# A change to a kernel

A Trainium2 kernel in Tile. Each change is traced through the code before it is run; then its result is given, and at the end why.

## The inputs

From the reference program:

~~~python
D_MODEL = 1024
BATCH = 1
SEQ = 512
DEPTH = 1
CHUNK = 64
EPS = 1e-6
A_HEADS = 8
A_DK = 128
A_DV = 256
CONV_W = 4
B_HEADS = 4
B_DK = 256
B_DV = 512
ROPE_BASE = 10000.0
D_FF = 4 * D_MODEL
A_QK = A_HEADS * A_DK
A_V = A_HEADS * A_DV
B_QK = B_HEADS * B_DK
B_V = B_HEADS * B_DV
IN_SIZES = (A_QK, A_QK, A_V, A_V, A_HEADS, A_HEADS, B_QK, B_QK, B_V, B_V, D_MODEL, D_MODEL)
D_IN = sum(IN_SIZES)
GRID_W = 64
HEAD_DIM = 64
NA_HEADS = 8
NA_KH_MAX = 8
NA_KW = 16
NA_QBLK = 16
NA_BAND = 2 * NA_KW
NA_W = NA_HEADS * HEAD_DIM
GQA_HEADS = 8
GQA_KV_HEADS = 2
GQA_QBLK = 128
ROPE_THETA = 10000.0
GQA_Q_W = GQA_HEADS * HEAD_DIM
GQA_KV_W = GQA_KV_HEADS * HEAD_DIM
MEM_TOKENS = 256
MEM_HEADS = 4
MEM_HEAD_DIM = 128
MEM_W = MEM_HEADS * MEM_HEAD_DIM
N_BRANCH = 3
BRANCH_WIDTH = 512
GATE_W = N_BRANCH * D_MODEL
IN_W = 3 * NA_W + GQA_Q_W + 2 * GQA_KV_W + MEM_W + GATE_W
N_EXPERTS = 16
EC_CAPACITY_FACTOR = 2
D_FF_EXPERT = 1024
LN_EPS = 1e-5
RMS_EPS = 1e-6
NEG_INF = -1e30
def setup_inputs(seed=0):
    out = dict(first_inputs(seed))
    for name, value in second_inputs(seed + 1).items():
        if name != "x":
            out[name + "_2"] = value
    return out
def setup_inputs(seed=0):
    import zlib
    import numpy as np
    out = dict(_drawn_inputs(seed))
    spreads = {}
    factors = {'b_gate_2': 8.0,
     'na_rpb_2': 8.0,
     'gqa_q_gain_2': 8.0,
     'gqa_k_gain_2': 8.0,
     'ln2_b_2': 2.75}
    for name, (base, spread) in spreads.items():
        noise = np.random.default_rng([zlib.crc32(name.encode()), seed]).standard_normal(out[name].shape)
        drawn = base * np.exp(spread * noise) if base else spread * noise
        out[name] = __import__('jax').numpy.asarray(drawn.astype(out[name].dtype))
    for name, factor in factors.items():
        out[name] = (out[name] * factor).astype(out[name].dtype)
    return out
~~~

## The kernel

This version passes the check below. Parts that the changes do not touch are left out, as marked.

~~~python
import math
from contextlib import ExitStack
from itertools import chain, islice as take
import numpy as np
import concourse.bass as bass
import concourse.tile as tile
from concourse import bacc, bass_utils, mybir
F32 = mybir.dt.float32
F32R = mybir.dt.float32r
I32 = mybir.dt.int32
U32 = mybir.dt.uint32
AF = mybir.ActivationFunctionType
OP = mybir.AluOpType
AX = mybir.AxisListType
PSUM = bass.MemoryType.PSUM
P = 128
D = 1024
T = 512
# ... lines 19 to 23 left out
def units_t(w):
    k, n = w.shape
# ... lines 26 to 28 left out
def units_o(w, kb=2):
    k, n = w.shape
# ... lines 31 to 36 left out
def shape_constants():
# ... lines 38 to 45 left out
    for s in (16, 32, 64):
        b = i // s
        lev.append(-((b[:, None] % 2 == 1) & (b[None, :] == b[:, None] - 1)).astype(f))
# ... lines 49 to 51 left out
    for h in range(4):
# ... lines 53 to 56 left out
        ret.append((m / 16.0).astype(f))
# ... lines 58 to 73 left out
def lay_out(a):
    a = {k: np.asarray(v) for k, v in a.items()}
    d = {}
    d["x"] = np.ascontiguousarray(a["x"][0].reshape(4, P, D).transpose(1, 0, 2))
# ... lines 78 to 85 left out
    d["w_brb"] = units_t(a["w_br_b"][0])
    d["w_o"] = units_o(a["w_out"][0])
# ... lines 88 to 102 left out
    d["v_gq"] = units_o(w[:, 1536:2048].reshape(D, 8, 64)[:, pair].reshape(D, 512))
# ... lines 104 to 107 left out
    d["v_mk"] = units_t(wm[:, :512])
# ... lines 109 to 111 left out
    wb = np.stack([wb[0], wb[1].reshape(8, 64, D)[pair].reshape(512, D), wb[2]])
# ... lines 113 to 123 left out
def na_bias(rpb):
# ... lines 125 to 127 left out
    for n, cb in enumerate((0, 1, 3)):
# ... lines 129 to 137 left out
class Builder:
    def __init__(self, tc, d, out, dump=None):
        self.tc, self.nc, self.d, self.out = tc, tc.nc, d, out
        self.dump = dump or (lambda name, ap: None)
    def load(self, pool, name, shape, src=None, eng=None, dtype=F32, tag=None, bufs=None):
        t = pool.tile(shape, dtype, name=name, tag=tag or name, bufs=bufs)
        src = self.d[name] if src is None else src
        dst = t if len(shape) == len(src.shape) else t.rearrange(
            {3: "p a b -> p (a b)", 4: "p a b c -> p (a b c)"}[len(shape)])
        (eng or self.nc.scalar).dma_start(dst, src)
        return t
    def unit(self, src, pool=None, bufs=None, tag=""):
        nc = self.nc
        if pool is not None:
            raw = self.wp.tile([P, 1024], F32, name="raw", tag="raw", bufs=self.RAW)
            nc.sync.dma_start(raw, src)
            hi = pool.tile([P, 1024], F32R, name="rhi", tag="rhi" + tag, bufs=bufs)
            lo = pool.tile([P, 1024], F32R, name="rlo", tag="rlo" + tag, bufs=bufs)
            self.split(hi, lo, raw)
            return hi, lo
        n = src.shape[1]
        raw = self.wp.tile([P, n], F32, name="raw", tag="raw", bufs=self.RAW)
        nc.sync.dma_start(raw, src)
        hi = self.wp.tile([P, n], F32R, name="whi", tag="whi", bufs=self.SPL)
        nc.scalar.copy(hi, raw)
        lo = self.wp.tile([P, n], F32R, name="wlo", tag="wlo", bufs=self.SPL)
        self.units += 1
        (nc.vector if self.units > self.SPL else nc.gpsimd).tensor_tensor(lo, raw, hi.bitcast(F32), OP.subtract)
        return hi, lo
    def mm3(self, ps, a, b, start, stop):
        mm = self.nc.tensor.matmul
        mm(ps, a[0], b[0], start=start, stop=False)
        mm(ps, a[0], b[1], start=False, stop=False)
        mm(ps, a[1], b[0], start=False, stop=stop)
# ... lines 172 to 174 left out
    def proj_t(self, srcs, x, n=T):
        ps = self.pp.tile([P, T], F32, name="mm", tag="mm")[:, :n]
        for g, src in enumerate(srcs):
            hi, lo = self.unit(src)
            for k in range(8):
                s = slice(k * P, k * P + P)
                self.mm3(ps, (hi[:, s], lo[:, s]), self.blk(x, g * 8 + k), g == 0 and k == 0,
                         g == len(srcs) - 1 and k == 7)
        return ps
# ... lines 184 to 186 left out
    def proj_o(self, srcs, x, k0=0, kb=2, nt=4, last=True):
        n = 1024 // kb
        ps = [self.pp.tile([P, T], F32, name="mm", tag="mm")[:, :n] for _ in range(nt)]
        for g, src in enumerate(srcs):
            hi, lo = self.unit(src)
            for tb in range(nt):
                for k in range(kb):
                    s = slice(k * n, k * n + n)
                    kk = k0 + g * kb + k
                    self.mm3(ps[tb], self.tok(x, kk, tb), (hi[:, s], lo[:, s]),
                             g == 0 and k == 0, g == len(srcs) - 1 and k == kb - 1)
        return ps
    def rsqrt(self, src, n):
# ... lines 200 to 204 left out
        v.tensor_scalar(i0, src.bitcast(I32), 1, None, op0=OP.logical_shift_right)
        v.tensor_scalar(y.bitcast(I32), i0, -1.0, float(0x5F3759DF), op0=OP.mult, op1=OP.add)
        if n == 1:
            half = self.sm.tile([P, 1], F32, name="rsh", tag="rsh")
            v.tensor_scalar(half, src, -0.5, None, op0=OP.mult)
        for _ in range(3):
            if n == 1:
                v.scalar_tensor_tensor(a, y, half, y, op0=OP.mult, op1=OP.mult)
            else:
                v.tensor_tensor(a, y, y, OP.mult)
                v.scalar_tensor_tensor(a, a, -0.5, src, op0=OP.mult, op1=OP.mult)
            v.scalar_tensor_tensor(y, a, 1.5, y, op0=OP.add, op1=OP.mult)
        return y
    def split(self, hi, lo, full):
        self.nc.scalar.copy(hi, full)
        self.nc.vector.tensor_tensor(lo, full, hi.bitcast(F32), OP.subtract)
# ... lines 221 to 223 left out
        for tb in range(4):
# ... lines 225 to 228 left out
    def layer1(self):
        tc, nc, d = self.tc, self.nc, self.d
        v, act, pe = nc.vector, nc.scalar, nc.tensor
        brb = ExitStack()
        with tc.tile_pool(name="l1c", bufs=1, reuse_waits="tile") as cp:
            xn = cp.tile([P, 8, T], F32R, name="xnhi"), cp.tile([P, 8, T], F32R, name="xnlo")
            with tc.tile_pool(name="xin", bufs=1, side="right", reuse_waits="tile") as xp:
                x = [self.load(xp, "x%d" % tb, [P, D], d["x"][:, tb], eng=nc.sync)
                     for tb in range(4)]
                pre = self.row(xp, 7, nc.gpsimd)
                wbd = self.load(cp, "w_bd", [P, 8, 16], eng=nc.sync)
                self.wbh = [cp.tile([P, 8, 16], F32R, name="wb" + c) for c in "hl"]
# ... lines 241 to 245 left out
                for tb in (0, 2):
                    v.tensor_scalar(ss[tb // 2], ss[tb // 2], 1.0 / D, EPS, op0=OP.mult, op1=OP.add)
# ... lines 248 to 250 left out
                for tb in range(4):
                    self.rows_to_cols(x[tb], tb, xn)
                self.split(*self.wbh, wbd)
            ncols = self.load(cp, "n_cols", [P, 18])
            self.dump("xnhi", xn[0].bitcast(F32))
            oa_d = self.dp.tile([P, 16, T], F32, name="oa_d")
            gate_d = self.dp.tile([P, 16, T], F32, name="gate_d")
            zb_d = self.dp.tile([P, 16, T], F32, name="zb_d")
            ob_d = self.dp.tile([P, 16, T], F32, name="ob_d")
            ya_d = self.dp.tile([P, 8, T], F32, name="ya_d")
            side = self.side_units(xn, gate_d, zb_d)
            self.rv = {h: cp.tile([P, 4, T], F32, name="rv", tag="rv", bufs=2) for h in range(2)}
            with tc.tile_pool(name="oan", bufs=1, reuse_waits="tile") as op:
                near = self.near(op, 2)
                self.gdn(xn, ncols, oa_d, near, side)
                self.branch_a(xn, oa_d, near, ya_d, take(side, self.SIDE[8]))
            bp = brb.enter_context(tc.tile_pool(name="brb", bufs=1, side="right", reuse_waits="tile"))
# ... lines 268 to 274 stand in the diff
        self.dump("ob", ob_d)
        self.dump("ya", ya_d)
        self.late = ExitStack()
        def late(name):
            return self.late.enter_context(
                tc.tile_pool(name=name, bufs=1, side="right", reuse_waits="tile"))
        with tc.tile_pool(name="l1m", bufs=1, reuse_waits="tile") as cp:
            mg = cp.tile([P, 8, T], F32R, name="mghi"), cp.tile([P, 8, T], F32R, name="mglo")
            def merge_in(i, ps):
                def get(src, tag):
                    t = self.wk.tile([P, T], F32, name=tag, tag=tag, bufs=2)
                    nc.gpsimd.dma_start(t, src)
                    return t
                ga, gb, ya = get(gate_d[:, i], "cy"), get(gate_d[:, 8 + i], "ct"), get(ya_d[:, i], "sd")
                v.scalar_tensor_tensor(ya, ga, 1.0, ya, op0=OP.add, op1=OP.mult)
                v.scalar_tensor_tensor(gb, gb, 1.0, ps, op0=OP.add, op1=OP.mult)
                v.tensor_tensor(ya, ya, gb, OP.add)
                act.activation(mg[0][:, i], ya, AF.Copy, scale=0.5)
# ... lines 293 to 298 stand in the diff
            self.dump("mghi", mg[0].bitcast(F32))
            lp = late("late1")
            x1 = cp.tile([P, 4, D], F32, name="x1")
# ... lines 302 to 308 stand in the diff
            self.mlp(x1, mg)
    def branch_a(self, xn, oa_d, near, ya_d, side):
        w = self.d["w_bra"]
        with self.tc.tile_pool(name="bra", bufs=1, reuse_waits="tile") as bp:
            oa = self.spooled(bp, oa_d, 14, near)
            for _ in side:
                pass
            for i in range(8):
                self.to_dram(ya_d[:, i], self.proj_t([w[i, 0], w[i, 1]], oa))
    def to_dram(self, dst, ps):
# ... lines 319 to 337 stand in the diff
    def put_block(self, dst, i, near, t):
        n = i - (dst.shape[1] - len(near[0]))
        if n < 0:
            self.nc.gpsimd.dma_start(dst[:, i], t)
        else:
            self.split(near[0][n], near[1][n], t)
    def mem_in(self, mem):
        for i in range(2):
            t = self.wp.tile([P, 4, 256], F32, name="raw", tag="raw", bufs=self.RAW)
            self.nc.sync.dma_start(t, self.d["memt"][:, i * 1024:i * 1024 + 1024].rearrange("p (a b) -> p a b", a=4))
            self.split(mem[0][:, 4 * i:4 * i + 4], mem[1][:, 4 * i:4 * i + 4], t)
    def row(self, pool, i, eng=None):
        t = pool.tile([P, D], F32, name="row%d" % i, tag="row%d" % i)
        (eng or self.nc.scalar).dma_start(t, self.d["n_rows"][i:i + 1, :].to_broadcast([P, D]))
        return t
    def sumsq(self, acc, parts):
        nc = self.nc
        s = self.sm.tile([P, len(parts)], F32, name="sq_p", tag="sq_p")
        for i, p in enumerate(parts):
            j = self.wk.tile([P, 1024], F32, name="junk", tag="junk", bufs=1)
            nc.scalar.activation(j[:, :p.shape[1]], p, AF.Square, accum_out=s[:, i:i + 1])
        if len(parts) == 2:
            nc.vector.tensor_tensor(acc, s[:, 0:1], s[:, 1:2], OP.add)
            return acc
        return s
    def rstd(self, parts, n, eps):
        nc = self.nc
        s = self.sm.tile([P, 1], F32, name="rst", tag="rst")
        s = self.sumsq(s, parts)
        nc.vector.tensor_scalar(s, s, 1.0 / n, eps, op0=OP.mult, op1=OP.add)
        return self.rsqrt(s, 1)
    def rows_to_cols(self, x, tb, dst):
        nc = self.nc
        ts = slice(tb * P, tb * P + P)
        for b in range(0, 8, 4):
            ps = self.pp.tile([P, T], F32, name="tp", tag="g").rearrange("p (b c) -> p b c", b=4)
            for j in range(4):
                nc.tensor.transpose(ps[:, j], x[:, (b + j) * P:(b + j) * P + P], self.ident)
            nc.scalar.copy(dst[0][:, b:b + 4, ts], ps)
# ... lines 377 to 383 stand in the diff
        for kk in range(m):
            if mid and kk == m // 2:
                mid()
            hi, lo = units[kk // 2]
# ... lines 388 to 398 stand in the diff
            for tb in range(4):
                nc.scalar.dma_start(x1[:, tb], d["x"][:, tb])
            turn = []
            for tb in range(4):
                mid = turn.pop(0) if len(turn) == 2 else None
                ps = [self.out_tb(w[c], mg, tb, None if c else mid) for c in range(2)]
                r = self.rstd(ps, float(D), EPS)
                for c in range(2):
                    s = slice(c * T, c * T + T)
                    t = self.wk.tile([P, T], F32, name="sd", tag="sd", bufs=2)
                    v.scalar_tensor_tensor(t, ps[c], r, post[:, s], op0=OP.mult, op1=OP.mult)
                    v.tensor_tensor(x1[:, tb, s], x1[:, tb, s], t, OP.add)
                r = self.rstd([x1[:, tb]], float(D), EPS)
                t = mp.tile([P, D], F32, name="hrow", tag="hrow", bufs=1)
                v.scalar_tensor_tensor(t, x1[:, tb], r, pre, op0=OP.mult, op1=OP.mult)
                turn.append(lambda t=t, tb=tb: self.rows_to_cols(t, tb, mg))
            ps = self.proj_o([d["v_mv"][0, g] for g in range(4)], mem, nt=2)
            turn[0]()
            for i in range(2):
                nc.scalar.copy(self.mv[:, i], ps[i])
            for i in range(self.EARLY):
                nc.scalar.copy(self.mk[:, i], self.proj_t([d["v_mk"][i, 0]], mem, 256))
            turn[1]()
    def mlp(self, x1, hn):
        tc, nc, d = self.tc, self.nc, self.d
        v, act = nc.vector, nc.scalar
        with tc.tile_pool(name="mlp", bufs=1, reuse_waits="tile") as mp:
            ah, al = self.x2t
            acc = mp.tile([P, 4, D], F32, name="acc")
            post = self.row(mp, 1)
            for f in range(4):
                for i in range(8):
                    ps = self.proj_t([d["w_up"][f * 8 + i, 0]], hn)
                    t = self.wk.tile([P, T], F32, name="cy", tag="cy", bufs=2)
                    act.activation(t, ps, AF.Relu)
                    v.tensor_tensor(t, t, ps, OP.mult)
                    self.split(ah[:, i], al[:, i], t)
                if f == 3:
                    mem = [t[:, 0:4].rearrange("p a (two b) -> p (a two) b", two=2) for t in hn]
                    self.mem_in(mem)
                for c in range(2):
                    s = slice(c * T, c * T + T)
                    srcs = [d["w_dn"][c, f * 4 + g] for g in range(4)]
                    if f == 3 and c == 1:
                        w = self.resident(srcs, mp)
                        for tb in range(4):
                            ps = self.out_tb(w, (ah, al), tb)
                            v.tensor_tensor(acc[:, tb, s], acc[:, tb, s], ps, OP.add)
                            r = self.rstd([acc[:, tb]], float(D), EPS)
                            v.scalar_tensor_tensor(acc[:, tb], acc[:, tb], r, post, op0=OP.mult, op1=OP.mult)
                            v.tensor_tensor(x1[:, tb], x1[:, tb], acc[:, tb], OP.add)
                            if tb == 3:
                                for i in range(self.EARLY, 4):
                                    act.copy(self.mk[:, i], self.proj_t([d["v_mk"][i, 0]], mem, 256))
                            self.rows_to_cols(x1[:, tb], tb, self.x2t)
                            nc.gpsimd.dma_start(self.x2_d[tb * P:tb * P + P], x1[:, tb])
                        continue
                    ps = self.proj_o(srcs, (ah, al))
                    for tb in range(4):
                        if f == 0:
                            act.copy(acc[:, tb, s], ps[tb])
                        else:
                            v.tensor_tensor(acc[:, tb, s], acc[:, tb, s], ps[tb], OP.add)
    def retention(self, xn, ncols, ob_d, near, zb_d, side, cp):
        tc, nc, d = self.tc, self.nc, self.d
        with tc.tile_pool(name="ret", bufs=1, reuse_waits="tile") as rp:
            rope = self.load(rp, "rope", [P, 2, T])
            nbh = rp.tile([P, 16], F32, name="nbh")
            nc.vector.tensor_scalar(nbh, ncols[:, 2:18], 0.5, None, op0=OP.mult)
            cur = {}
            for _ in self.ret_proj(0, xn, cur, rp, rope):
                pass
            for h in range(4):
                nxt = {}
                fill = [self.ret_proj(h + 1, xn, nxt, rp, rope)] if h < 3 else []
                if h in (1, 2):
                    self.rv[h + 1] = cp.tile([P, 4, T], F32, name="rv", tag="rv", bufs=2)
                    fill.append(self.ret_v(h + 1, xn))
                fill.append(take(side, self.RSIDE[h]))
                self.merge(self.ret_head(h, cur, ob_d, near, zb_d, rp, nbh), chain(*fill), 2)
                cur = nxt
    def ret_proj(self, h, xn, cur, rp, rope):
# ... lines 481 to 483 left out
        for n, base in (("q", 0), ("k", 8)):
            o = [[rp.tile([P, T], F32R, name="r%s%d%s" % (n, i, c)) for c in "hl"] for i in range(2)]
            cur[n] = o
            p1 = self.proj_t([d["w_qkb"][base + 2 * h, 0]], xn)
            yield
            p2 = self.proj_t([d["w_qkb"][base + 2 * h + 1, 0]], xn)
            for i, (c1, c2, op) in enumerate(((cos, sin, OP.subtract), (sin, cos, OP.add))):
                t = [rp.tile([P, T], F32, name="rt", tag="rt", bufs=4) for _ in range(2)]
# ... lines 492 to 494 left out
                self.split(*o[i], t[0])
            yield
    def ret_v(self, h, xn):
        ps = self.proj_o([self.d["w_vb"][h, g] for g in range(4)], xn)
        for tb in range(4):
            self.nc.scalar.copy(self.rv[h][:, tb], ps[tb])
        yield
    def ret_head(self, h, cur, ob_d, near, zb_d, rp, nbh):
# ... lines 503 to 506 left out
        for b in range(4):
            z = rp.tile([P, T], F32, name="rz", tag="rz", bufs=4)
            nc.gpsimd.dma_start(z, zb_d[:, 4 * h + b])
            zs.append(z)
        dec = rp.tile([P, T], F32, name="dec", tag="dec", bufs=2)
        nc.scalar.dma_start(dec, self.d["ret"][:, h * T:h * T + T])
        vs = [rp.tile([P, 4, T], F32R, name="rv" + c) for c in "hl"]
        for i in range(2):
            self.split(vs[0][:, 2 * i:2 * i + 2], vs[1][:, 2 * i:2 * i + 2], vv[:, 2 * i:2 * i + 2])
        pt = []
        for i in range(4):
# ... lines 518 to 522 left out
            t = rp.tile([P, T], F32, name="rt", tag="rt", bufs=4)
            v.tensor_tensor(t[:, :n], ps[:, :n], dec[:, :n], OP.mult)
            pt.append([rp.tile([P, T], F32R, name="pt%d%s" % (i, c)) for c in "hl"])
            self.split(pt[i][0][:, :n], pt[i][1][:, :n], t[:, :n])
        yield
        o = rp.tile([P, 4, T], F32, name="ro", tag="ro", bufs=1)
        for j in range(4):
            ps = pp.tile([P, T], F32, name="rp", tag="g")
# ... lines 531 to 533 left out
            act.copy(o[:, j], ps)
# ... lines 535 to 539 left out
        for b in range(4):
# ... lines 541 to 545 left out
            self.put_block(ob_d, 4 * h + b, near, t)
            yield
    def side_units(self, xn, gate_d, zb_d):
        nc, d = self.nc, self.d
        for i in range(32):
            ps = self.proj_t([(d["w_gb"] if i < 16 else d["w_gate"])[i % 16, 0]], xn)
# ... lines 552 to 557 left out
    def gdn(self, xn, ncols, oa_d, near, side):
# ... lines 559 to 561 left out
        with tc.tile_pool(name="gdn", bufs=1, reuse_waits="tile") as gp:
# ... lines 563 to 576 left out
            l_d = [self.dp.tile([NT, P * P + P], F32, name="l_d%d" % i) for i in range(2)]
            t_d = [self.dp.tile([NT, P * P + P], F32, name="t_d%d" % i) for i in range(2)]
            for t in t_d:
                nc.gpsimd.dma_start(self.whole(t), zero.rearrange("p (t c) -> p t c", t=NT))
            g_d = self.dp.tile([8, T], F32, name="g_d")
# ... lines 582 to 586 left out
            act.copy(bds, bps)
# ... lines 588 to 618 left out
            act.copy(gts, gt)
# ... lines 620 to 627 left out
            self.dump("beta", beta)
            self.dump("gc", gc)
# ... lines 630 to 634 left out
            for h in range(8):
                nxt = {}
                dense = [self.gdn_z(h, xn, cur, gp)]
                if h < 7:
                    dense.append(self.gdn_proj(h + 1, xn, nxt, gp, cw))
                else:
                    dense += [self.ret_v(i, xn) for i in range(2)]
                dense.append(take(side, self.SIDE[h]))
                self.merge(self.gdn_head(h, cur, oa_d, near, **par), chain(*dense), 2)
# ... lines 644 to 653 left out
    def gdn_proj(self, h, xn, cur, gp, cw):
# ... lines 655 to 658 left out
        for u, dst in ((8 + h, kq[:, 0]), (h, kq[:, 1]), (16 + 2 * h, vv[:, 0]), (17 + 2 * h, vv[:, 1])):
            self.conv_silu(self.proj_t([d["w_qkvz"][u, 0]], xn), cw[:, u], dst)
            yield
    def gdn_z(self, h, xn, cur, gp):
        nc, d = self.nc, self.d
        for e in range(2):
            zp = self.proj_t([d["w_qkvz"][32 + 2 * h + e, 0]], xn)
# ... lines 666 to 669 left out
            cur["zs"].append(zs)
            yield
    def conv_silu(self, ps, cwb, out, bufs=2):
# ... lines 673 to 675 left out
        act.activation(y, ps, AF.Copy, scale=cwb[:, 3:4])
# ... lines 677 to 684 left out
    def gdn_head(self, h, cur, oa_d, near, gp, cw, nah, dmask, lev, eye, ones, beta, gc, egc, egl, ld,
# ... lines 686 to 691 left out
        def tl(name, shape, bufs=1):
            return gp.tile(shape, F32, name=name, tag=name, bufs=bufs)
# ... lines 694 to 702 left out
        for tb in range(NT):
            pe.transpose(kps[:, tb], k[:, tb * P:tb * P + P], ident)
        ss = self.sm.tile([P, 8], F32, name="ss8", tag="ss8")
        for tb in range(NT):
# ... lines 707 to 711 left out
        for tb in range(NT):
# ... lines 713 to 727 left out
        for tb in range(NT):
# ... lines 729 to 733 left out
        for tb in range(NT):
# ... lines 735 to 777 left out
        for tb in range(NT):
            pe.transpose(tps[:, tb], tm[:, tb], ident)
        tt = tl("tt", [P, NT, P], 2)
        act.copy(tt, tps)
        for i in range(3):
# ... lines 783 to 794 left out
            if i < 2:
# ... lines 796 to 799 left out
                act.copy(tm, yp)
            yield
        u = tl("u", [P, NT, 2 * P])
        for tb in range(NT):
# ... lines 804 to 809 left out
        for tb in range(1, NT):
# ... lines 811 to 819 left out
        for tb in range(NT):
# ... lines 821 to 827 left out
            if tb < 3:
# ... lines 829 to 831 left out
                if tb == 0:
                    act.copy(S2, ps2)
# ... lines 834 to 838 left out
            act.copy(on[:, tb], po[:, :256])
# ... lines 840 to 842 left out
        for tb in range(NT):
# ... lines 844 to 850 left out
        for tb in range(NT):
            v.tensor_scalar(on[:, tb], on[:, tb], ss[:, tb:tb + 1], None, op0=OP.mult)
        yield
        for e in range(2):
# ... lines 855 to 860 left out
            self.put_block(oa_d, 2 * h + e, near, oa)
            yield
    def layer2(self):
        tc, nc, d = self.tc, self.nc, self.d
        v = nc.vector
        with tc.tile_pool(name="l2", bufs=1, reuse_waits="tile") as cp:
            y_d = self.dp.tile([P, 12, T], F32, name="y_d")
            gate_d = self.dp.tile([P, 24, T], F32, name="gate2_d")
            bg = self.load(cp, "bgate", [P, 24])
            v.tensor_scalar(bg, bg, 0.5, None, op0=OP.mult)
            gates = self.gates2(self.x2t, gate_d, bg)
            self.ynear = near = self.near(cp, 1)
            self.attention(y_d, gates)
            self.dump("yhi", y_d)
            with tc.tile_pool(name="yt", bufs=1, reuse_waits="tile") as bp:
                yt = self.spooled(bp, y_d, 11, near)
                for _ in gates:
                    pass
                self.late.close()
                self.ew = [self.right("ew1")]
                self.acc = self.right("acc").tile([P, 4, D], F32, name="acc")
                self.x3_d = self.dp.tile([T, D], F32, name="x3_d")
                for tb in range(4):
                    nc.gpsimd.dma_start(self.acc[:, tb], self.x2_d[tb * P:tb * P + P])
                mp = self.late.enter_context(
                    tc.tile_pool(name="mg2", bufs=1, side="right", reuse_waits="tile"))
                mg = tuple(zip(*[[mp.tile([P, 8, P], F32R, name="mg%s%d" % (c, tb)) for c in "hl"]
                                 for tb in range(4)]))
                mg = list(mg[0]), list(mg[1])
                self.merge2(yt, gate_d, mg)
        self.wkp.close()
        with self.late:
            self.mix2(mg)
    def right(self, name):
        return self.keep.enter_context(self.tc.tile_pool(name=name, bufs=1, side="right", reuse_waits="tile"))
    def attention(self, yt, gates):
        tc, nc, d = self.tc, self.nc, self.d
        v, act, pe = nc.vector, nc.scalar, nc.tensor
        x = self.x2t
        with tc.tile_pool(name="att", bufs=1, reuse_waits="tile") as ap:
            self.ap = ap
            cur = {}
            with tc.tile_pool(name="na", bufs=1, reuse_waits="tile") as self.np:
# ... lines 904 to 907 left out
            with tc.tile_pool(name="gqa", bufs=1, reuse_waits="tile") as self.np:
# ... lines 909 to 911 left out
    def na_proj(self, x, cur):
# ... lines 913 to 916 left out
        vd = self.dp.tile([T, T], F32, name="vna_d")
        ps = self.proj_o([d["v_v"][0, g] for g in range(4)], x)
        for tb in range(4):
            t = self.wk.tile([P, T], F32, name="sd", tag="sd", bufs=2)
            nc.scalar.copy(t, ps[tb])
# ... lines 922 to 929 left out
        for j in range(4):
            ps = self.proj_t([d["v_qk"][j, 0]], x).rearrange("p (r c q) -> p c r q", r=8, c=4)
            nc.scalar.activation(q[:, j].rearrange("p (c r q) -> p c r q", r=8, c=4), ps, AF.Copy, scale=0.125)
            yield
            nc.scalar.copy(k[:, j], self.proj_t([d["v_qk"][4 + j, 0]], x))
# ... lines 935 to 941 left out
    def out_rows(self, y_d, blk, ps, view=None):
# ... lines 943 to 946 left out
        nc.scalar.copy(o, ps)
        self.put_block(y_d, blk, self.ynear, t)
    def na_heads(self, j, cur, yt):
# ... lines 950 to 954 left out
        for o in range(2):
            h = 2 * j + o
            rows = slice(o * 64, o * 64 + 64)
# ... lines 958 to 962 left out
            for cb in range(4):
# ... lines 964 to 966 left out
                pe.matmul(ps[:, cb % 2].rearrange("p (r c) -> p r c", r=8),
                          q4[rows, cb * P:cb * P + P], k4[rows, :, band:band + 32],
# ... lines 969 to 979 left out
            for hf in range(2):
# ... lines 981 to 983 left out
                act.copy(pt[:, hf], tp)
            yield
            for cb in range(4):
                for hf in range(2):
                    pe.matmul(pv[rows, cb * P:cb * P + P], cur["nv"][:, cb * 2 + hf, h * 64:h * 64 + 64],
# ... lines 989 to 991 left out
    def gqa_proj(self, x, cur):
# ... lines 993 to 1002 left out
        ps = self.proj_o([d["v_gq"][0, g] for g in range(4)], x)
        for tb in range(4):
            act.copy(raw[:, tb, 0:8], ps[tb].rearrange("p (a b) -> p a b", a=8))
        yield
        ps = self.proj_o([d["v_gkv"][0, g] for g in range(2)], x, kb=4)
        for tb in range(4):
            act.copy(raw[:, tb, 8:10], ps[tb][:, 0:128].rearrange("p (a b) -> p a b", a=2))
            act.copy(vg[:, tb], ps[tb][:, 128:256].rearrange("p (a b) -> p a b", a=2))
        yield
        ms = np_.tile([P, 40], F32, name="gms")
        for tb in range(4):
# ... lines 1014 to 1020 left out
        for tb in range(4):
# ... lines 1022 to 1025 left out
            x1, x2 = t2[:, :, :, 0], t2[:, :, :, 1]
# ... lines 1027 to 1029 left out
            v.tensor_tensor(m[0], x1, c, OP.mult)
            v.tensor_tensor(m[1], x2, s, OP.mult)
            v.tensor_tensor(m[2], x1, s, OP.mult)
            v.tensor_tensor(m[3], x2, c, OP.mult)
            nc.gpsimd.tensor_tensor(x1, m[0], m[1], OP.subtract)
# ... lines 1035 to 1037 left out
            act.copy(qh, t[:, 0:8])
# ... lines 1039 to 1041 left out
            act.copy(k4[:, :, 0], k2)
            v.tensor_tensor(k4[:, :, 1], k2, k4[:, :, 0].bitcast(F32), OP.subtract)
            ts = slice(tb * P, tb * P + P)
            for i in range(3):
# ... lines 1046 to 1049 left out
                act.copy((qt[:, 4 * i:4 * i + 4] if i < 2 else kt)[:, :, ts], tp.rearrange("p (i c) -> p i c", i=4))
            yield
    def gqa_heads(self, j, cur, yt):
# ... lines 1053 to 1055 left out
        for qb in range(4):
            qs = slice(qb * P, qb * P + P)
            for o in range(2):
# ... lines 1059 to 1070 left out
                act.copy(pts[o][:, :, qs], tp.rearrange("p (k c) -> p k c", k=4))
                yield
        pv = pp.tile([P, T], F32, name="gpv", tag="g")
        for kb in range(4):
# ... lines 1075 to 1079 left out
    def qm_proj(self, x, cur):
        q = cur["mq"] = self.np.tile([P, 4, T], F32, name="mq")
        for j in range(4):
            self.nc.scalar.activation(q[:, j], self.proj_t([self.d["v_qm"][j, 0]], x), AF.Copy,
                                      scale=128.0 ** -0.5)
            yield
    def mem_head(self, j, cur, yt):
# ... lines 1087 to 1091 left out
        for hf in range(2):
            ps = pp.tile([P, T], F32, name="ms", tag="g").rearrange("p (a c) -> p a c", a=2)
            for i in range(2):
                qb = 2 * hf + i
                pe.matmul(ps[:, i], cur["mq"][:, j, qb * P:qb * P + P], self.mk[:, j], start=True, stop=True)
# ... lines 1097 to 1105 left out
        for m in range(2):
# ... lines 1107 to 1110 left out
            act.copy(pt, tp)
            pe.matmul(pv, self.mv[:, m, j * P:j * P + P], pt, start=m == 0, stop=m == 1)
        yield
        self.out_rows(yt, 8 + j, pv)
    def gates2(self, x, gate_d, bg):
        nc, d = self.nc, self.d
        for i in [br * 8 + b for b in range(8) for br in range(3)]:
            ps = self.proj_t([d["v_gate"][i, 0]], x)
# ... lines 1119 to 1122 left out
    def merge2(self, yt, gate_d, mg):
        tc, nc, d = self.tc, self.nc, self.d
        v, act = nc.vector, nc.scalar
        for pr in range(4):
            un = [self.unit(d["v_br"][pr, i]) for i in range(3)]
            for o in range(2):
                b = 2 * pr + o
                s = None
                for br in range(3):
                    ps = self.pp.tile([P, T], F32, name="mm", tag="mm")
                    for k in range(4):
                        n = o * 12 + br * 4 + k
                        hi, lo = un[n // 8]
                        c = slice(n % 8 * P, n % 8 * P + P)
                        self.mm3(ps, (hi[:, c], lo[:, c]), self.blk(yt, br * 4 + k),
# ... lines 1138 to 1144 left out
                for tb in range(4):
                    ts = slice(tb * P, tb * P + P)
                    hi, lo = self.tok(mg, b, tb)
                    act.activation(hi, s[:, ts], AF.Copy, scale=0.5)
                    v.scalar_tensor_tensor(lo, s[:, ts], 0.5, hi.bitcast(F32), op0=OP.mult, op1=OP.subtract)
    def mean_rstd(self, st):
        v = self.nc.vector
        n = st.shape[1]
# ... lines 1153 to 1158 left out
    def mix2(self, mg):
# ... lines 1160 to 1163 left out
        with tc.tile_pool(name="mix2", bufs=1, reuse_waits="tile") as mp:
            ps = self.proj_o([d["v_o"][0, i] for i in range(4)], mg)
            w = self.resident([d["v_o"][1, i] for i in range(4)], mp)
            wr, lc = self.load(mp, "w_rt", [P, 8, 16]), self.load(mp, "lncols", [P, 2, 8])
            st = mp.tile([P, 4, 2, 6], F32, name="st")
            lf = mp.tile([P, 4, 16], F32, name="lf")
# ... lines 1170 to 1176 left out
            def logits(tb, h):
# ... lines 1178 to 1181 left out
                xt = mp.tile([P, 4, P], F32, name="x3t", tag="x3t", bufs=3)
                act.copy(xt, tp.rearrange("p (a b) -> p a b", a=4))
# ... lines 1184 to 1194 left out
            def fix(tb):
                r, nb = norm[tb]
                t = mp.tile([P, 16], F32, name="lt", tag="lt", bufs=2)
                v.scalar_tensor_tensor(t, cg, nb, cb, op0=OP.mult, op1=OP.add)
                v.scalar_tensor_tensor(lf[:, tb], lg[tb], r, t, op0=OP.mult, op1=OP.add)
            def rows(tb):
# ... lines 1201 to 1209 left out
            def softmax(i):
                x = lf[:, 2 * i:2 * i + 2]
                nm = mp.tile([P, 2], F32, name="rnm", tag="rnm", bufs=2)
                sums = mp.tile([P, 2], F32, name="rsum", tag="rsum", bufs=2)
# ... lines 1214 to 1223 left out
            def rest(tb):
                logits(tb, 1)
                fix(tb)
                if tb < 2:
                    rows(tb)
# ... lines 1229 to 1232 left out
            for tb in range(4):
                ps = self.out_tb(w, mg, tb, (lambda: rest(tb - 1)) if tb else None)
                if tb == 0:
                    wg, cg, cb = self.router(mp, wr, lc)
# ... lines 1237 to 1239 left out
                if tb == 0:
                    g, b = self.row(mp, 2), self.row(mp, 3)
# ... lines 1242 to 1244 left out
            rows(2)
            rows(3)
    def router(self, mp, wr, lc):
        v, pe = self.nc.vector, self.nc.tensor
        one = mp.tile([P, 1], F32, name="one")
        v.memset(one, 1.0)
        wg, wb = (mp.tile([P, 8, 16], F32, name="w" + c) for c in "gb")
        part = mp.tile([P, 2, 16], F32, name="part")
        for i, t in enumerate((wg, wb)):
            v.tensor_tensor(t, wr, lc[:, i].unsqueeze(2).to_broadcast([P, 8, 16]), OP.mult)
            v.tensor_reduce(part[:, i], t.rearrange("p a b -> p b a"), AX.X, OP.add)
        ps = self.pp.tile([P, T], F32, name="cc", tag="g")
        pe.matmul(ps[:, 0:32], one.to_broadcast([P, P]), part.rearrange("p a b -> p (a b)"), start=True, stop=True)
        c = mp.tile([P, 32], F32, name="cgb")
        v.tensor_copy(c, ps[:, 0:32])
        return wg, c[:, 0:16], c[:, 16:32]
    def slab(self, keep=False):
        pool, i = self.ring.pop(0)
        if not keep:
            self.ring.append((pool, i))
        return pool.tile([P, 2048], F32, name="ew%d" % i, tag="ew%d" % i)
    def expert_weights(self, e):
        nc, d = self.nc, self.d
        wg, wd = [], []
        for k in range(8):
            wg.append(self.slab())
# ... lines 1271 to 1273 left out
        for q in range(4):
            wd.append(self.slab().rearrange("p (two n) -> p two n", two=2))
            src = d["w_ed"][e, q * 256:q * 256 + 256].rearrange("(two p) n -> p two n", two=2)
            if e == NE - 1 and q == 3:
                for i in range(2):
                    nc.sync.dma_start(wd[q][:, i], src[:, i])
            else:
                nc.sync.dma_start(wd[q], src)
        return wg, wd
    def expert_rows(self, xp, pp, gi, pair):
        nc = self.nc
        xs = xp.tile([P, D], F32, name="xs", tag="xs")
# ... lines 1286 to 1288 left out
        for h in range(2):
# ... lines 1290 to 1293 left out
            nc.scalar.copy(xst[:, 4 * h:4 * h + 4], tp.rearrange("p (a b) -> p a b", a=4))
        return xst
    def top_tokens(self, xp, pp, flip, other):
# ... lines 1297 to 1304 left out
        def find(r, src):
            s = slice(r * 8, r * 8 + 8)
            v.max_index(idx[:, s], vals[:, 0, s], src)
# ... lines 1308 to 1318 left out
        ps = pp.tile([P, T], F32, name="rt", tag="tp", bufs=3)
        ps2 = pp.tile([P, T], F32, name="rt", tag="tp", bufs=3)
        late = xp.tile([64, 2, 16], F32, name="late")
# ... lines 1322 to 1324 left out
        v.tensor_copy(late.rearrange("p a b -> p (a b)"), ps2[:64, 64:96])
        for o in range(2):
            rows = slice(o * 64, o * 64 + 64)
            for i in range(2):
                pe.matmul(ps[rows, i * 8:i * 8 + 8], vals[:16, i], self.ident[:16, o:16:2], start=True, stop=True)
        for o in range(2):
            rows = slice(o * 64, o * 64 + 64)
            pe.matmul(ps2[rows, 0:16], flip[:, rows], late[:, :, o::2], start=True, stop=True)
# ... lines 1333 to 1346 left out
        for o in range(2):
            rows = slice(o * 64, o * 64 + 64)
            for i in range(2):
                pe.matmul(ps[rows, 16 + i * 16:32 + i * 16], vals[:16, i], self.ident[:16, :16], start=True, stop=True)
        pe.matmul(ps2[:, 16:48], flip, late.rearrange("p a b -> p (a b)"), start=True, stop=True)
        merged(idf, 16, 16)
        v.tensor_tensor(gate, ps[:, 16:32], rv[:, 16:32], OP.max)
        for o in range(2):
            rows = slice(o * 64, o * 64 + 64)
            v.tensor_scalar(si[rows], idf[rows, 15:16], 2.0, float(o), op0=OP.mult, op1=OP.add)
        return gate, idf, gi, si
    def experts(self):
# ... lines 1359 to 1361 left out
        with ExitStack() as pools:
            def pool(name, **kw):
                return pools.enter_context(tc.tile_pool(name=name, bufs=1, reuse_waits="tile", **kw))
            w2, sp, w3, xp, w5, w6 = (pool(n) for n in ("ew2", "exs", "ew3", "ex", "ew5", "ew6"))
            w4 = pool("ew4", side="right")
            pp = pools.enter_context(tc.tile_pool(name="ps4", bufs=1, space=PSUM))
# ... lines 1368 to 1375 left out
            for e in range(NE):
                oh = xp.tile([P, T], F32 if e == NE - 1 else F32R, name="oh", tag="oh")
                v.tensor_scalar(oh, iota, idf[:, e:e + 1], None, op0=OP.is_equal)
                wg, wd = ws.pop(0)
                if 0 < e < NE - 1:
                    ws.append(self.expert_weights(e + 1))
# ... lines 1382 to 1394 left out
                if e % 2 and e < NE - 1:
                    xsts.append(self.expert_rows(xp, pp, gi, (e + 1) // 2))
                if e == NE - 6:
                    rows = self.final_weights()
# ... lines 1399 to 1401 left out
                if e == NE - 3:
                    g2, b2 = self.spread(pp, *rows)
# ... lines 1404 to 1410 left out
                act.copy(at, tp.rearrange("p (a b) -> p a b", a=4))
# ... lines 1412 to 1433 left out
    def final_weights(self):
        gb = self.slab(True)
        rows = gb[:4, 3 * T:]
        self.nc.gpsimd.dma_start(rows, self.d["n_rows"][4:6].rearrange("a (b c) -> (a b) c", b=2))
        return gb, rows
    def spread(self, pp, gb, rows):
        nc = self.nc
        for i in range(4):
            ps = pp.tile([P, T], F32, name="tp", tag="tp", bufs=3)
            nc.tensor.matmul(ps, self.ident[:4, i:i + 1].to_broadcast([4, P]), rows, start=True, stop=True)
            nc.scalar.copy(gb[:, i * T:i * T + T], ps)
        return gb[:, :D], gb[:, D:]
    def final_rows(self, xp, pp, oh, g, b, sp):
# ... lines 1447 to 1451 left out
        ps = bank()
        for tb in range(4):
            pe.transpose(ps[:, tb * 64:tb * 64 + 64], oh[:64, tb * P:tb * P + P], self.ident[:64, :64])
        half = sp[:, :D].rearrange("p (a b) -> p a b", a=2)
        oht = sp[:, D + T:D + T + 256].rearrange("p (a b) -> p a b", a=4)
        act.copy(oht.rearrange("p a b -> p (a b)"), ps[:, :256])
# ... lines 1458 to 1462 left out
        for i, row in enumerate((g, b)):
            nc.gpsimd.tensor_copy(half[:64, i], row[:64, :T])
            nc.gpsimd.tensor_copy(half[64:, i], row[64:, T:])
        st = xp.tile([P, 4, 2, 6], F32, name="fst")
        for tb in range(4):
# ... lines 1468 to 1473 left out
        for tb in range(4):
            if tb % 2 == 0:
                fin.append(self.slab(True).rearrange("p (a b) -> p a b", a=2))
# ... lines 1477 to 1481 left out
    def last_rows(self, xp, pp, dn, gate, si, pm, half, fin, own):
        nc = self.nc
        v, act, pe = nc.vector, nc.scalar, nc.tensor
        for tb in range(4):
            nc.sync.dma_start(self.out[tb * P:tb * P + P], fin[tb // 2][:, tb % 2])
        z = xp.tile([P, T], F32, name="z", tag="sg")
        act.copy(z, own)
# ... lines 1489 to 1494 left out
        v.bn_aggr(ag, st)
        ps = pp.tile([P, T], F32, name="tp", tag="tp", bufs=3)
        pe.matmul(ps[:, 0:2], pm[:, 0], ag, start=True, stop=True)
        pe.matmul(ps[:, 2:3], pm[:, 1], ag[:, 0:1], start=True, stop=True)
        q = xp.tile([P, 4], F32, name="zq")
        v.tensor_copy(q[:, 0:3], ps[:, 0:3])
        v.scalar_tensor_tensor(q[:, 3:4], q[:, 2:3], q[:, 2:3], q[:, 1:2], op0=OP.mult, op1=OP.add)
        v.tensor_scalar(q[:, 3:4], q[:, 3:4], LN_EPS, None, op0=OP.add)
        t = xp.tile([P, T], F32, name="zt", tag="oh")
        act.activation(t, half[:, 0], AF.Copy, scale=q[:, 0:1])
        nc.gpsimd.tensor_tensor(zg, zg, t, OP.subtract)
        r = self.rsqrt(q[:, 3:4], 1)
        v.scalar_tensor_tensor(z, zg, r, half[:, 1], op0=OP.mult, op1=OP.add)
        nc.gpsimd.indirect_dma_start(
            self.out.rearrange("t (two e) -> (t two) e", two=2),
            bass.IndirectOffsetOnAxis(ap=si[:, 0:1], axis=0), z, None)
    def build(self):
        tc, nc = self.tc, self.nc
        self.RAW, self.SPL = 3, 3
        self.EARLY = 1
        self.RING = 5, 3, 4, 4, 4, 1
        self.units = 0
        self.SIDE = (3, 3, 3, 2, 3, 2, 2, 2, 3)
        self.RSIDE = (2, 0, 0, 3)
        self.GATES = 5, 16
        with tc.tile_pool(name="const", bufs=1) as cp, \
                tc.tile_pool(name="small", bufs=4) as self.sm, \
                tc.tile_pool(name="dram", bufs=1, space=bass.MemoryType.DRAM) as self.dp, \
                ExitStack() as self.keep:
            self.rt = cp
            self.ident = self.load(cp, "ident", [P, P])
            self.dense()
            self.experts()
    def dense(self):
        tc = self.tc
        with tc.tile_pool(name="psd", bufs=4, space=PSUM) as self.pp, \
                tc.tile_pool(name="wts", bufs=1, reuse_waits="tile") as self.wp, \
                ExitStack() as self.wkp:
            self.wk = self.wkp.enter_context(tc.tile_pool(name="work", bufs=1, reuse_waits="tile"))
            self.layer1()
            with self.late:
                self.dump("x2", self.x2_d)
                self.layer2()
                self.dump("x3", self.x3_d)
def build(arrays, dump=None):
    nc = bacc.Bacc("TRN2", target_bir_lowering=False, num_devices=1)
    d = {k: nc.dram_tensor(k, a.shape, mybir.dt.from_np(a.dtype), kind="ExternalInput").ap()
         for k, a in arrays.items()}
    out = nc.dram_tensor("out", (T, D), F32, kind="ExternalOutput").ap()
    with tile.TileContext(nc) as tc:
        b = Builder(tc, d, out, dump(nc) if dump else None)
        b.build()
    return nc
def kernel(**inputs):
# ... lines 1549 to 1551 left out
    return r.results[0]["out"].reshape(1, T, D)
~~~

## The check

Each version is built for the chip and then run in the instruction-level simulator with its race detector on. The run must end, and the outputs must be finite and agree with the reference within bounds. A version can fail by a data race, a semaphore race, a deadlock, NaN or inf, wrong values, a read of memory that it has not written, or a refusal by the build. The simulator fills memory that was never written with NaN and refuses most reads of bytes that still belong to an earlier tile. Tile gives a tile its slot at its first write; tiles of one tag take their slots in the order in which the code first writes them, while other ready work may be reordered; a deadlock over slots is found when the kernel is built.

## Change 1, to the kernel above

~~~diff
--- before.py
+++ after.py
@@ -268,7 +268,7 @@
             near = self.near(bp, 4)
             self.retention(xn, ncols, ob_d, near, zb_d, side, cp)
             ob = self.spooled(brb.enter_context(
-                tc.tile_pool(name="brb2", bufs=1, side="right", reuse_waits="tile")), ob_d, 12, near)
+                tc.tile_pool(name="brb2", bufs=1, side="right", reuse_waits="tile")), ob_d, 12, near, side="right")
             for _ in side:
                 pass
         self.dump("oa", oa_d)
@@ -293,6 +293,7 @@
                 v.scalar_tensor_tensor(mg[1][:, i], ya, 0.5, mg[0][:, i].bitcast(F32),
                                        op0=OP.mult, op1=OP.subtract)
             rows = self.row(cp, 0), self.row(cp, 6)
+            ahead = self.resident([d["w_o"][0, g] for g in range(2)], cp, "a")
             with brb:
                 for i in range(8):
                     merge_in(i, self.proj_t([d["w_brb"][i, 0], d["w_brb"][i, 1]], ob))
@@ -302,7 +303,7 @@
             self.x2_d = self.dp.tile([T, D], F32, name="x2_d")
             self.mk = lp.tile([P, 4, 256], F32, name="mk")
             self.mv = lp.tile([P, 2, T], F32, name="mv")
-            self.mix1(mg, x1, rows)
+            self.mix1(mg, x1, rows, ahead)
             self.dump("x1", x1)
             lp = late("late2")
             self.x2t = lp.tile([P, 8, T], F32R, name="x2hi"), lp.tile([P, 8, T], F32R, name="x2lo")
@@ -319,19 +320,20 @@
         t = self.wk.tile([P, T], F32, name="sd", tag="sd", bufs=2)
         self.nc.scalar.copy(t, ps)
         self.nc.gpsimd.dma_start(dst, t)
-    def spooled(self, pool, src, n, near=((), ())):
+    def spooled(self, pool, src, n, near=((), ()), **kw):
         nc = self.nc
         out = [], []
         tiles = [[pool.tile([P, min(2, n - i), T], F32R, name="sp%s%d" % (c, i)) for c in "hl"]
                  for i in range(0, n, 2)]
-        for i, (hi, lo) in enumerate(tiles):
-            m = hi.shape[1]
-            t = pool.tile([P, 2, T], F32, name="spraw", tag="spraw", bufs=3)[:, :m]
-            nc.gpsimd.dma_start(t, src[:, 2 * i:2 * i + m])
-            self.split(hi, lo, t)
-            for j in range(m):
-                out[0].append(hi[:, j])
-                out[1].append(lo[:, j])
+        with self.tc.tile_pool(name="spr", bufs=3, reuse_waits="tile", **kw) as rp:
+            for i, (hi, lo) in enumerate(tiles):
+                m = hi.shape[1]
+                t = rp.tile([P, 2, T], F32, name="spraw", tag="spraw")[:, :m]
+                nc.gpsimd.dma_start(t, src[:, 2 * i:2 * i + m])
+                self.split(hi, lo, t)
+                for j in range(m):
+                    out[0].append(hi[:, j])
+                    out[1].append(lo[:, j])
         return [a + list(b) for a, b in zip(out, near)]
     def near(self, pool, n):
         return [[pool.tile([P, T], F32R, name="near%s%d" % (c, i)) for i in range(n)] for c in "hl"]
@@ -377,7 +379,7 @@
             nc.vector.tensor_tensor(dst[1][:, b:b + 4, ts], ps, dst[0][:, b:b + 4, ts].bitcast(F32),
                                     OP.subtract)
     def resident(self, srcs, pool, tag=""):
-        return [self.unit(s, pool, len(srcs), tag) for s in srcs]
+        return [self.unit(s, pool, 2, "%s%d" % (tag, i // 2)) for i, s in enumerate(srcs)]
     def out_tb(self, units, x, tb, mid=None):
         ps = self.pp.tile([P, T], F32, name="mm", tag="mm")
         m = 2 * len(units)
@@ -388,11 +390,12 @@
             s = slice(kk % 2 * 512, kk % 2 * 512 + 512)
             self.mm3(ps, self.tok(x, kk, tb), (hi[:, s], lo[:, s]), kk == 0, kk == m - 1)
         return ps
-    def mix1(self, mg, x1, rows):
+    def mix1(self, mg, x1, rows, ahead):
         nc, d = self.nc, self.d
         v = nc.vector
         with self.tc.tile_pool(name="mix", bufs=1, reuse_waits="tile") as mp:
-            w = [self.resident([d["w_o"][c, g] for g in range(4)], mp, str(c)) for c in range(2)]
+            w = [self.resident([d["w_o"][c, g] for g in range(0 if c else len(ahead), 4)], mp, str(c)) for c in range(2)]
+            w[0] = ahead + w[0]
             post, pre = rows
             mem = mp.tile([P, 8, 256], F32R, name="memhi"), mp.tile([P, 8, 256], F32R, name="memlo")
             self.mem_in(mem)
~~~

### Trace

1. The hunks, in order.
- `layer1`, `spooled` call for `ob`: gains `side="right"`; pools `brb`, `brb2`.
- `layer1`: new `ahead`, two `w_o[0, g]` units in pool `l1m`, tags `rhia0`, `rloa0`; uses `raw` in `wts`.
- The `mix1` call passes `ahead`.
- `spooled`: `spraw` moves into a nested pool `spr` (`bufs=3`) that closes before the return.
- `resident`: `bufs` becomes 2, and the tag gains the suffix `i // 2`. Callers: `layer1`, `mix1`, `mlp`, `mix2`.
- `mix1`: for `c == 0` only units 2 and 3 are loaded; `w[0] = ahead + w[0]`.

2. Do the new tags give each live tile a slot? `unit` makes `tag="rhi" + tag, bufs=bufs` and the same for `rlo`.
- `ahead`, tag "a": i = 0, 1 give "a0", "a0". Two tiles, 2 slots.
- `mix1`, c = 0: `range(2, 4)`, i = 0, 1 give "00", "00". Two tiles, 2 slots.
- `mix1`, c = 1: `range(0, 4)` gives "10", "10", "11", "11". Two tiles per tag.
- `mlp`, `self.resident(srcs, mp)`: "0", "0", "1", "1". It is called once, under `f == 3 and c == 1`.
- `mix2`: the same four tags, called once, in its own pool.
All four units stay live over `for tb in range(4)`, so a third tile on a two-slot tag could wait for ever. No tag receives a third tile. The strings "00", "10", "11" are distinct within pool `mix`. No slot cycle arises here.

3. Is the order of the weights kept? `len(ahead)` is 2, since `resident` returns one `(hi, lo)` pair per source. `w[0]` holds g = 0, 1 from `ahead`, then g = 2, 3. In `out_tb`, `m = 2 * len(units)` = 8.
- kk = 0: `units[0]`, columns 0:512, start set.
- kk = 3: `units[1]`, columns 512:1024, still from `ahead`.
- kk = 4: `units[2]` = `w_o[0, 2]`, columns 0:512.
- kk = 7: `units[3]` = `w_o[0, 3]`, columns 512:1024, stop set.
Each kk meets the source it met before, so the sums are unchanged. For c = 1, `0 if c else len(ahead)` gives 0 and all four units load.

4. Who writes `ahead` before its first read, and is its pool alive? In `unit`: `nc.sync.dma_start(raw, src)` writes `raw` [128, 1024]; `split` writes `hi` whole by `scalar.copy(hi, full)` and `lo` whole by `vector.tensor_tensor`. All operands are SBUF, start at partition 0, and the DMA is F32 to F32 with no cast. The first reader outside `unit` is `mm3` in `out_tb`. `cp` is `l1m`, and `self.mix1(...)` is called inside its `with`, so the tiles outlive their last read at tb = 3. The source is an input tensor that nothing writes.

5. Neighbours of the two added loads. On the sync queue they come before the 16 `w_brb` loads and take two turns of the three `raw` slots. A `raw` slot is freed after the ScalarE copy and the VectorE subtract, which need a slot for `rhia0`/`rloa0` in `l1m`. `l1m` opens after `l1c` has closed, so those bytes wait on the last readers of `l1c` tiles and of pools nested in it: retention and the drained `side` units. Do those readers wait on anything traced after `ahead`? `for _ in side: pass` stands before `l1m` opens, so every `raw` tile they use is written earlier in code order. The dependence runs one way, and the `w_brb` loads are at worst delayed.

6. Does anything read `spraw` after `spr` closes? `out` collects only `hi[:, j]` and `lo[:, j]`, which belong to `pool`. `t` is read only by `self.split(hi, lo, t)` inside the `with`.
- n = 12 (`ob`): 6 pairs, m = 2; trips 0, 1, 2 take three slots, trip 3 waits for the release of one of them after its split; the last reads `src[:, 10:12]`. 12 + 4 near = 16 blocks.
- n = 14 (`oa`): 7 pairs, last `src[:, 12:14]`; 14 + 2 = 16.
- n = 11 (`y_d`): the last has m = 1, `src[:, 10:11]` into `t[:, :1]`, and the split reads the same slice; 11 + 1 = 12.
The slot count is still 3, now from the pool's `bufs=3`. The DMAs still read blocks that `put_block` sent to DRAM, since `n < 0` there holds for i below 12, 14 and 11.

7. Is the nesting of pools sound? `brb2` is entered while the arguments are evaluated, so `spr` opens on the right after it and closes before it. In `branch_a` and `layer2` no keyword is passed; `spr` opens after `bra` or `yt` on the default side and closes first. The `tiles` list is built before `spr` opens, and these three outer pools receive no printed `tile()` call afterwards. After the close, the next pools to take those bytes (`late1`, `ew1`, `ret`) write them only after the splits, through the release of each `spraw` tile; `reuse_waits="tile"` is set on `spr`.

8. Space. `spraw` is 2 × 512 × 4 = 4 KiB per slot, 12 KiB in all; it has moved and is now given back early. `ahead` is 4 tiles × 4 KiB = 16 KiB in `l1m`, while `mix` falls from 64 KiB of resident weights to 48 KiB, so the total during `mix1` is the same. `l1m` keeps 16 KiB more during the merge loop and `mlp`.
- Merge loop: `l1m` = `mg` 32 + rows 8 + `x1` 16 + `ahead` 16 = 72; `brb` 16; `brb2` 48, down from 60; `wts` 9 slots × 4 = 36; `work` at least `cy` 4, `ct` 4, `sd` 4, `junk` 4. Sum 188 KiB, a net growth of 4 KiB.
- `mlp`: `l1m` 72; `acc` 16, row 4, resident 32; `late1` 8; `late2` 32; `wts` 36; `work` 16 or more. Sum 216 KiB from printed lines, before `ident` and `small`.

9. The 216 KiB exceeds the roughly 208 KiB that the Trainium skill, SBUF — State Buffer, gives as usable after the descriptor scratch out of 224 active, so the sum is redone in bytes. Before the change: `l1m` 57344, `mlp` 53248, late pools 40960, `wts` 36864, `work` 16384, `ident` 512: 205312, under about 212,800. After: 205312 + 16384 = 221696, which is about 8,900 over about 212,800 and 7680 under 229376. The excess arises when pool `mlp` opens with `l1m` still open, because `self.mlp(x1, mg)` is inside its `with`.

10. Is about 212,800 the binding limit? The passing `mix1` phase is a test: `l1m` 57344, `mix` 65536 + `mem` 16384 + `hrow` 4096, `late1` 8192, `wts` 36864, `work` 16384, `ident` 512 = 205312, also under it, so no conflict. The kernel issues GpSimd DMAs, whose descriptor rings live in that scratch. The split of `rhi` into tags of two lowers the granule but not the total: all eight tiles are read at tb = 3, beside `acc`, `x1`, `ah`, `al` and `hn`. The `ahead` tiles are dead by then, yet their pool is open, and no printed line hands those bytes to `mlp`.

11. Weighing. Tags, weight order, first writes and nesting close. The one fault is space in `mlp`: 221696 bytes against about 212992, certain at build if an open pool keeps its full size. The doubt is whether the budget here is larger. The forecast is a refusal for lack of SBUF.

Verdict before the run: the build refuses it (chance of passing: 42 in 100).

### Result

The version was refused by the build.

~~~text
ValueError: Not enough space for pool "mlp" with 52 kb per partition, max_allocated=0 in MemoryType.SB. There was 38.59375 kb per partition left
  Pool allocated at kernel.py:428
  line 1553, in kernel: nc = build(arrays)
  line 1549, in build: b.build()
  line 1523, in build: with tc.tile_pool(name="const", bufs=1) as cp, \
~~~

## Trying a fix

Step 9 found this: pool `mlp` needs 52 KiB while `l1m` still holds the 16 KiB of `ahead`, and 38.59375 KiB are left, 13.40625 too few. The `ahead` tiles need a pool that spans the merge loop and `mix1` but closes before `mlp` opens.

~~~diff
--- before.py
+++ after.py
@@ -294,5 +294,7 @@
                                        op0=OP.mult, op1=OP.subtract)
             rows = self.row(cp, 0), self.row(cp, 6)
-            ahead = self.resident([d["w_o"][0, g] for g in range(2)], cp, "a")
+            early = ExitStack()
+            ahead = self.resident([d["w_o"][0, g] for g in range(2)], early.enter_context(
+                tc.tile_pool(name="early", bufs=1, reuse_waits="tile")), "a")
             with brb:
                 for i in range(8):
@@ -304,5 +306,6 @@
             self.mk = lp.tile([P, 4, 256], F32, name="mk")
             self.mv = lp.tile([P, 2, T], F32, name="mv")
-            self.mix1(mg, x1, rows, ahead)
+            with early:
+                self.mix1(mg, x1, rows, ahead)
             self.dump("x1", x1)
             lp = late("late2")
~~~

Pool `early` opens above `l1m`, encloses `mix` and closes before `mlp`, whose room becomes 54.59375 KiB against 52. The `mix1` phase totals what it did before the change: 16 KiB in `early` plus 48 of weights replace 64. `x1` is requested from `l1m` while `early` is open; tags of `wts` are likewise first requested under nested pools. A hidden slot deadlock is the remaining risk, and a small one, since the `raw` order runs one way. Chance of passing: 86 in 100.

The patched version passed the check.

The run confirms that `mlp` fits once `early` has closed, and that no slot deadlock or race shows in this check; the patched version was not run on a chip. The patch cures the fault for the check and keeps the prefetch, the nested `spr` pool and the split tags. It adds no order between instructions by its own lines. The 54.59375 KiB is derived and printed by no run; the pass shows only that 52 fit. Step 9 found the place and the cause; the 38.59375 KiB left come from the build's message, and the 13.40625 KiB follow from it, not from step 9, whose own excess was about 8,900 bytes.

## Why change 1 failed

The deciding rule follows from the refusal and the repair: when a pool opens, every pool still open on the stack counts at its full size, whether or not its tiles are still read. The bytes by which `mix` shrank do not help, since `mix` has closed before `mlp` opens. Before the change the weights of `w_o` all lived in `mix`, so they were handed back in time; that is what protected these lines.

On a chip. The build refuses this version, so no program exists and nothing reaches a chip.

The trace in hindsight. Steps 8 and 9 decided it, and they hold on the totals that matter: `l1m` at 72 KiB stays open under `mlp`. Step 7 names `late1`, `ew1` and `ret` as the pools that next take the bytes of `spr`; no printed line gives addresses, so that list is unsupported, and it does not bear on the fault. The sums 221696 and 205312 omit `small` and the rest of `const`, so the excess of about 8,900 bytes over about 212,800 was a floor; the build's figure is 13728 bytes. The refusal and the pass of the patched version settle the doubts of step 11: an open pool keeps its size, and the budget is not larger by enough.

To carry over. When a prefetch moves tiles from a short-lived pool into an enclosing one, redo the SBUF sum at every later pool opening inside that enclosing `with`, counting the dead tiles until their pool closes.
